# A change to a kernel

A Trainium2 kernel in raw Bass. Each change is traced through the code before it is run; then its result is given, and at the end why.

## The inputs

From the reference program:

~~~python
D_MODEL = 1024
BATCH = 1
SEQ = 512
DEPTH = 2
HEAD_DIM = 64
ROPE_THETA = 10000.0
NORM_EPS = 1e-6
BLOCK = 128
A_HEADS = 6
IDX_HEADS = 8
IDX_DIM = 64
TOPK_MAX = 256
B_GROUPS = ((128, 1), (512, 4), (2048, 16))
B_HEADS_PER_GROUP = 4
B_HEADS = B_HEADS_PER_GROUP * len(B_GROUPS)
C_HEADS = 8
C_KV_HEADS = 2
C_WINDOW = 128
N_BRANCHES = 3
D_FF = 4 * D_MODEL
IN_WIDTHS = (A_HEADS * HEAD_DIM, HEAD_DIM, HEAD_DIM,
             IDX_HEADS * IDX_DIM, IDX_DIM, IDX_HEADS,
             B_HEADS * HEAD_DIM, B_HEADS * HEAD_DIM, B_HEADS * HEAD_DIM,
             C_HEADS * HEAD_DIM, C_KV_HEADS * HEAD_DIM, C_KV_HEADS * HEAD_DIM,
             N_BRANCHES * D_MODEL)
IN_WIDTH = sum(IN_WIDTHS)
SB_HEADS = 4
MLA_HEADS = 4
RWKV_HEADS = 8
SB_WIDTH = SB_HEADS * HEAD_DIM
MLA_WIDTH = MLA_HEADS * HEAD_DIM
RWKV_WIDTH = RWKV_HEADS * HEAD_DIM
MIX_WIDTH = SB_WIDTH + MLA_WIDTH + RWKV_WIDTH
MLA_Q_LORA = 192
MLA_KV_LORA = 128
MLA_NOPE_DIM = 64
MLA_ROPE_DIM = 32
def setup_inputs(seed=0):
    out = dict(first_inputs(seed))
    for name, value in second_inputs(seed + 1).items():
        if name != "x":
            out[name + "_2"] = value
    return out
def setup_inputs(seed=0):
    import zlib
    import numpy as np
    out = dict(_drawn_inputs(seed))
    spreads = {}
    factors = {'idx_k_norm': 3.262,
     'sinks': 8.0,
     'mla_q_norm_2': 8.0,
     'mla_kv_norm_2': 8.0,
     'rwkv_w2_2': 3.809,
     'rwkv_a0_2': 6.695,
     'rwkv_gn_g_2': 8.0,
     'rwkv_gn_b_2': 8.0,
     'ffn_conv_b_2': 8.0}
    for name, (base, spread) in spreads.items():
        noise = np.random.default_rng([zlib.crc32(name.encode()), seed]).standard_normal(out[name].shape)
        drawn = base * np.exp(spread * noise) if base else spread * noise
        out[name] = __import__('jax').numpy.asarray(drawn.astype(out[name].dtype))
    for name, factor in factors.items():
        out[name] = (out[name] * factor).astype(out[name].dtype)
    return out
~~~

## The kernel

This version passes the check below. Parts that the changes do not touch are left out, as marked.

~~~python
from contextlib import ExitStack
import numpy as np
import concourse.bass as bass
from concourse import mybir
F32 = mybir.dt.float32
F32R = mybir.dt.float32r
I32 = mybir.dt.int32
ALU = mybir.AluOpType
ACT = mybir.ActivationFunctionType
AX_X = mybir.AxisListType.X
P = 128
L = 512
D = 1024
DC = D // P
TB = L // P
DEPTH = 2
# ... lines 17 to 29 left out
ROOM = 53208
# ... lines 31 to 41 left out
N_P1 = 33
C1_INV, C1_SIGN, C1_ID, C1_ONE, C1_BLK, C1_CAUSAL, C1_WIN, C1_DIL = 0, 1, 2, 130, 258, 386, 514, 770
C1_DIL16 = C1_DIL + 4 * L
N_C1 = C1_DIL16 + 2 * P
# ... lines 46 to 70 left out
    def up(self, instruction, by=1):
        instruction.then_inc(self.sem, by)
        self.n += by
        return self.sem, self.base + self.n
class Banks:
    def __init__(self, start=0, count=8):
        self.fills, self.at, self.next, self.count = [start] * 8, {}, 0, count
# ... lines 78 to 81 left out
        self.at[name] = (b, self.fills[b], 0)
    def plan_body(self, names, times):
        at = []
        before = list(self.fills)
# ... lines 86 to 94 left out
def build(nc, d, debug=False, stop=None):
    ctx = ExitStack()
    with ctx:
        sems = []
        def sem(name):
            x = ctx.enter_context(nc.semaphore(name))
            sems.append(x)
            return x
        def sb(name, shape, dt=F32):
            return ctx.enter_context(nc.sbuf_tensor(name, shape, dt))
        def place(name, at, *shape, dt=F32):
            n = int(np.prod(shape))
            assert at >= 0 and at + n <= ROOM
            return nc.alloc_sbuf_tensor_at(name, [P, *shape], dt, offset=BASE + 4 * at)
        h = place("h", 0, DC, L)
        cst = place("cst", 4096, 4800)
        prm = place("prm", 8896, 200)
        small = place("small", 9096, 64)
        ctx.enter_context(nc.sbuf_tensor("fence", [P, ROOM], F32))
        ps = ctx.enter_context(nc.psum_tensor("ps", [P, 8, L], F32))
        SHARED = ("rope_arg", "rope_sin", "squared", "root", "normed", "o_kept", "h_ready", "mixed", "w_hi", "w_lo",
                  "sq_used", "u_hi", "u_lo", "m_hi", "ahead", "ln_out", "spread", "turned", "part_hi", "part_lo", "next_hi",
                  "next_lo", "kept_prm", "u_lo_dve")
        EVEN = ("row_min", "exped", "den_ready", "scaled", "scaled_dve", "first_hi", "hidden_kept", "slab_used", "relu_kept", "hid_sq", "q_kept",
# ... lines 119 to 123 left out
        sets = []
        for turn, names in enumerate((SHARED + EVEN, SHARED + ODD)):
            sems = []
            own = [sem(f"{n}_{turn}") for n in ("act_own", "dve_own", "loaded")]
# ... lines 128 to 133 stand in the diff
            nums = [x.num for x in sems]
            assert sorted(nums) == list(range(min(nums), max(nums) + 1))
            sems, full, read, landed, S, act_own, dve_own, loaded = sets[1 if sems is sets[0][0] else 0]
            nc.gpsimd.sem_clear(range(min(nums), max(nums) + 1))
        ident = cst[:, C1_ID:C1_ID + P]
        ones = cst[:, C1_ONE:C1_ONE + P]
        blk = cst[:, C1_BLK:C1_BLK + P]
        causal = cst[:, C1_CAUSAL:C1_CAUSAL + P]
# ... lines 142 to 145 left out
        cos, sin = place("cos", 52184, L)[:, :], place("sin", 52696, L)[:, :]
# ... lines 147 to 154 left out
        def weight_room(tag, at, raws, width=2048, split_at=None):
            raw = place(f"raw_{tag}", at, raws, width)
            hi_at, lo_at = split_at or (at + raws * width, at + (raws + 2) * width)
            hi, lo = place(f"w_hi_{tag}", hi_at, 2, width, dt=F32R), place(f"w_lo_{tag}", lo_at, 2, width, dt=F32R)
# ... lines 159 to 163 left out
        def fetch_ahead(sy, raw, w, k, width):
            for j in range(2):
                sy.dma_start(raw[:, j, 0:width], w[bass.ds(layer, 1), k + j, :, 0:width].rearrange("a p c -> p (a c)"))\
                  .then_inc(S["ahead"], 16)
            sy.wait_ge(S["ahead"], 32)
# ... lines 169 to 172 left out
        def come_ahead(sy):
            for j in range(2):
                sy.sem_inc(landed[j], 16)
        def bank_to_fill(pe, jobs, name, it=None):
# ... lines 177 to 182 left out
        def bank_filled(eng, jobs, name, it=None):
            b, n, per = jobs.at[name]
            eng.wait_ge(full[b], it * per + n if per else n)
            return b
        def read_of(jobs, name, it=None):
# ... lines 188 to 210 left out
        def square_adds(pool, total, sq, count=DC - 1):
# ... lines 212 to 217 left out
        def token_root(act, jobs, name):
            act.wait_ge(*read_of(jobs, name))
            nc.scalar.activation(token_cols, token_cols, ACT.Sqrt).then_inc(S["root"], 1)
        def token_inverse(dve, jobs, name, own, roots=1, eps=1e-6):
            b = bank_filled(dve, jobs, name)
            nc.vector.tensor_scalar(token_cols, ps[:, b, 0:2 * TB:2], 1.0 / D, eps, ALU.mult, ALU.add).then_inc(read[b], 1)
            dve.wait_ge(S["root"], roots)
            dve.wait_ge(*own.up(nc.vector.reciprocal(token_cols, token_cols)))
            nc.vector.tensor_copy(flat[:, :, :], token_cols.unsqueeze(2).to_broadcast([P, TB, P])).then_inc(S["spread"], 1)
# ... lines 227 to 234 left out
        def apply_and_low(dve, gain):
            for c in range(DC):
                nc.vector.scalar_tensor_tensor(normed[:, c, :], h[:, c, :], prm[:, gain + c:gain + c + 1], RSTD, ALU.mult, ALU.mult)\
                  .then_inc(S["normed"], 1)
# ... lines 239 to 248 stand in the diff
        def wait_low(pe, c):
            pe.wait_ge(S["u_lo_dve" if c % 2 else "u_lo"], c // 2 + 1)
        def norm_root(act, jobs, name, r):
            act.wait_ge(*read_of(jobs, name))
            nc.scalar.activation(r, r, ACT.Sqrt).then_inc(S["root"], 1)
# ... lines 254 to 258 left out
        def norm_apply(dve, gain, r, x, dst=None, lo=False):
            for c in range(DC):
                if c >= 4 and dst is None:
                    dve.wait_ge(S["u_lo"], c - 3)
                nc.vector.scalar_tensor_tensor(x[:, c % 4, :] if dst is None else dst[:, c, :], h[:, c, :],
                                               prm[:, gain + c:gain + c + 1], r, ALU.mult, ALU.mult)\
# ... lines 265 to 269 left out
        def split_u_hi(act, x):
            for c in range(DC):
                act.wait_ge(S["normed"], c + 1)
                nc.scalar.activation(u_hi[:, c, :], x[:, c % 4, :], ACT.Copy).then_inc(S["u_hi"], 1)
        def lo_chunk(eng, x, c):
            eng.wait_ge(S["u_hi"], c + 1)
            eng.tensor_tensor(u_lo[:, c, :], x[:, c % 4, :], u_hi[:, c, :].bitcast(F32), ALU.subtract).then_inc(S["u_lo"], 1)
# ... lines 277 to 279 left out
        def split_w_hi(act, W, k, count, width=2048):
            raw, hi, lo = W
            nc.scalar.activation(hi[:, k % 2, 0:width], raw[:, k % raw.shape[1], 0:width], ACT.Copy).then_inc(S["w_hi"], 1)
        def split_w_lo(dve, W, k, count, width=2048):
            raw, hi, lo = W
            dve.wait_ge(S["w_hi"], count)
            nc.vector.tensor_tensor(lo[:, k % 2, 0:width], raw[:, k % raw.shape[1], 0:width],
                                    hi[:, k % 2, 0:width].bitcast(F32), ALU.subtract).then_inc(S["w_lo"], 1)
# ... lines 288 to 300 left out
        def dense_tile(pe, jobs, name, W, k, half, first_wait=None, it=None, x=None, first=0):
            b = bank_to_fill(pe, jobs, name, it)
            x_hi, x_lo = (u_hi, u_lo) if x is None else x
            w_hi, w_lo = (w[:, k % 2, 0:2048].rearrange("p (k c) -> p k c", c=256)[:, :, half * P:(half + 1) * P]
# ... lines 305 to 311 left out
        SLABS = (0, S1_V, S1_V + 3, 2, 3, 4, 12, 1, 5, 6, 7, 8, 9, 10, 11, S1_V + 1, S1_V + 2)
        SHARED_TILE = {T_IK: T_AK, T_CK: T_CK + 1}
        V_WIDTH = (2 * 256 - 56, 2 * 256)
        WA_raw, WA_lo = place("raw_a", 19912, 4, 2048), place("w_lo_a", 19912, 4, 2048, dt=F32R)
# ... lines 316 to 321 stand in the diff
            of = lambda k: d["w1"][layer:layer + 1, k, :, 0:2048].rearrange("a p (k c) -> p (a k) c", c=256)
            if k >= S1_V:
                first = i if i % 2 else i - 1
                to = WA_raw[:, i % 4, :].rearrange("p (k c) -> p k c", c=512)
                rows = slice((i - first) * DC // 2, (i - first + 1) * DC // 2)
                return [(to[:, :, 256 * e:256 * (e + 1)], of(SLABS[first + e])[:, rows, :]) for e in range(2)]
            shared = [(t, o) for t, o in SHARED_TILE.items() if t // 2 == k]
            if not shared:
                return [(to, of(k))]
            t, o = shared[0]
            a, b = t % 2 * P + HD, o % 2 * P
            at = [(slice(0, a), k, slice(0, a)), (slice(a, a + HD), o // 2, slice(b, b + HD)), (slice(a + HD, 256), k, slice(a + HD, 256))]
            return [(to[:, :, x], of(j)[:, :, y]) for x, j, y in at if x.start < x.stop]
        AHEAD_DMAS = 1 + sum(len(w1_pieces(0, i)) for i in range(AHEAD))
        def fetch_next(sy, layer):
            sy.dma_start(prm[:, 0:N_P1], d["prm1"][layer:layer + 1].rearrange("a p c -> p (a c)")).then_inc(S["ahead"], 16)
            for i in range(AHEAD):
                for to, of in w1_pieces(layer, i):
                    sy.dma_start(to, of).then_inc(S["ahead"], 16)
        def next_hi(act, i):
            act.wait_ge(S["ahead"], 16 * AHEAD_DMAS)
            nc.scalar.activation(WA_hi[:, i, :], WA_raw[:, i, :], ACT.Copy).then_inc(S["next_hi"], 1)
        def next_lo(dve, i):
            dve.wait_ge(S["next_hi"], i + 1)
            nc.vector.tensor_tensor(WA_lo[:, i, :], WA_raw[:, i, :], WA_hi[:, i, :].bitcast(F32), ALU.subtract)\
              .then_inc(S["next_lo"], 1)
# ... lines 348 to 352 left out
        def fetch_next2(sy, layer, room):
            sy.wait_ge(S["kept_prm"], 1)
            sy.dma_start(prm[:, 0:N_P2], d["prm2"][layer:layer + 1].rearrange("a p c -> p (a c)")).then_inc(S["ahead"], 16)
            sy.wait_ge(*room)
            for i in range(AHEAD):
                to = WP_raw[:, i, :].rearrange("p (k c) -> p k c", c=256)
                cols = lambda k, at, n: (d["w2"][layer:layer + 1, k, :, 0:2048]
                                         .rearrange("a p (k c) -> p (a k) c", c=256)[:, :, at:at + n])
                if SLABS2[i] == T2_CQ // 2:
                    sy.dma_start(to[:, :, 0:SWAP_TO], cols(T2_CQ // 2, 0, SWAP_TO)).then_inc(S["ahead"], 16)
                    sy.dma_start(to[:, :, SWAP_TO:256], cols(T2_KRS // 2, SWAP_AT, RD)).then_inc(S["ahead"], 16)
                else:
                    sy.dma_start(to, cols(SLABS2[i], 0, 256)).then_inc(S["ahead"], 16)
        def next_hi2(act, i):
            act.wait_ge(S["ahead"], 16 * (AHEAD + 2))
            nc.scalar.activation(WP_hi[:, i, :], WP_raw[:, i, :], ACT.Copy).then_inc(S["next_hi"], 1)
        def next_lo2(dve, i):
            dve.wait_ge(S["next_hi"], i + 1)
            nc.vector.tensor_tensor(WP_lo[:, i, :], WP_raw[:, i, :], WP_hi[:, i, :].bitcast(F32), ALU.subtract)\
              .then_inc(S["next_lo"], 1)
        def last_in(jobs, bank):
            return max((n, name) for name, (b, n, _) in jobs.at.items() if b == bank)[1]
        jobs = Banks()
        jobs.plan("sum")
        with nc.Block() as block:
            @block.sync
# ... lines 379 to 399 stand in the diff
                dve.wait_ge(landed[0], 32)
                inv2pi, magic = float(np.float32(1 / (2 * np.pi))), 12582912.0
                c1 = 6.28125
                c2 = float(np.float32(2 * np.pi - c1))
# ... lines 404 to 406 left out
                t = own.up(nc.vector.tensor_scalar(ikn, swp[:, 1, :], cst[:, C1_INV:C1_INV + 1], None, ALU.mult))
                dve.wait_ge(*t)
                for dst, quarter in ((sin, 0.0), (cos, 0.25)):
# ... lines 410 to 413 left out
                    t = own.up(nc.vector.tensor_scalar(iksq, iksq, magic, None, ALU.subtract))
# ... lines 415 to 418 left out
                    dve.wait_ge(*t)
                    t = own.up(nc.vector.scalar_tensor_tensor(dst, iksq, -c3, dst, ALU.mult, ALU.add))
                    dve.wait_ge(*t)
                    t = own.up(nc.vector.tensor_scalar(dst, dst, float(np.float32(quarter * 2 * np.pi)), 3.1415925,
# ... lines 423 to 446 stand in the diff
            of_slab = lambda k: [t for t in (2 * k, 2 * k + 1) if k < S1_V and t < N_QK and t not in SHARED_TILE.values()]
            TILES = [t for k in SLABS for t in of_slab(k)]
            INDEX = [(b, hp) for b in range(1, TB) for hp in range(IDX_HEADS // 2)]
            INDEX_AT = [4 + i for i in range(len(INDEX))]
# ... lines 451 to 454 left out
            def landings(i):
                return 16 * sum(1 if j < AHEAD else len(w1_pieces(0, j)) for j in range(i % 4, i + 1, 4))
            jobs = Banks(count=6)
            halves = ps[:, 6:8, :]
            for i, k in enumerate(SLABS):
# ... lines 460 to 464 left out
                for t in of_slab(k):
                    jobs.plan(("t", t))
                    n = TILES.index(t)
                    if n in INDEX_AT:
                        b, hp = INDEX[INDEX_AT.index(n)]
                        for e in range(2):
# ... lines 471 to 476 stand in the diff
                    pe.wait_ge(S["slab_lo"], i - FULL_LO + 1)
            def split_a_hi(act, jobs, i):
                if i < len(SLABS):
                    act.wait_ge(landed[i % 4], landings(i))
                    if i - 3 == VPAIR[0]:
                        act.wait_ge(S["v_half"], 1)
                    elif i >= 3:
# ... lines 484 to 489 stand in the diff
                   .then_inc(done, 1)
            with nc.Block() as block:
                @block.sync
                def _(sy, jobs=jobs):
                    come_ahead(sy)
                    for i, k in list(enumerate(SLABS))[AHEAD:]:
                        if i >= 4:
                            b, n, _ = jobs.at[last_of(i - 4)]
# ... lines 498 to 503 stand in the diff
                        bs = [bank_to_fill(pe, jobs, ("t", t)) for t in ts]
                        tiles = [(ps[:, b, :], *(w.rearrange("p (k c) -> p k c", c=256)[:, :, t % 2 * P:(t % 2 + 1) * P]
                                                 for w in (WA_hi[:, i % 3, :], WA_lo[:, i % 4, :]))) for b, t in zip(bs, ts)]
# ... lines 507 to 514 left out
                    def values(i, s):
                        for kh in range(2):
                            slab_ready(pe, i + kh)
                            w_hi, w_lo = (w.rearrange("p (k c) -> p k c", c=512)[:, :, 0:V_WIDTH[s]]
                                          for w in (WA_hi[:, (i + kh) % 3, :], WA_lo[:, (i + kh) % 4, :]))
                            for tb in range(TB):
                                b = bank_to_fill(pe, jobs, ("v", s, tb)) if kh == 0 else jobs.at["v", s, tb][0]
                                tok = slice(tb, L, TB) if s == 1 else slice(tb * P, (tb + 1) * P)
# ... lines 523 to 534 left out
                    def index(b, hp):
                        if b == 1:
                            pe.wait_ge(S["roped"], 1 + TILES.index(T_IQ + hp))
                        for e in range(2):
                            bank = bank_to_fill(pe, jobs, ("index", b, 2 * hp + e))
                            r = slice(HD * e, HD * e + HD)
# ... lines 541 to 551 left out
                                tile(i, t)
                            n = TILES.index(t)
                            if n in INDEX_AT:
                                index(*INDEX[INDEX_AT.index(n)])
# ... lines 556 to 562 stand in the diff
                        if i >= 2:
                            act.wait_ge(S["roped"], i - 1)
                        for q in range(4):
                            o = q ^ 1
                            nc.scalar.activation(halves[32 * q:32 * q + 32, i % 2, :], src[32 * o:32 * o + 32, :],
                                                 ACT.Copy).then_inc(S["swapped"], 1)
# ... lines 569 to 576 left out
                    for i, k in enumerate(SLABS):
                        if i in VPAIR:
# ... lines 579 to 584 left out
                            for tb in range(TB):
                                b = bank_filled(act, jobs, ("v", s, tb))
                                if s == 1:
                                    nc.scalar.activation(bv[:, tb, 256:768], ps[:, b, :], ACT.Copy).then_inc(read[b], 1)
                                else:
                                    at = 256
                                    nc.scalar.activation(bv[:, tb, 0:256], ps[:, b, 0:256], ACT.Copy)
                                    nc.scalar.activation(av[:, tb, :], ps[:, b, at:at + HD], ACT.Copy)
                                    nc.scalar.activation(cv[:, tb, :], ps[:, b, at + HD:at + 3 * HD], ACT.Copy)
                                    nc.scalar.activation(iw[:, tb, :], ps[:, b, at + 3 * HD:at + 3 * HD + IDX_HEADS], ACT.Copy,
# ... lines 595 to 608 left out
                                if n - 1 in INDEX_AT:
                                    index(*INDEX[INDEX_AT.index(n - 1)])
                            split_a_hi(act, jobs, i + 3)
                @block.gpsimd
# ... lines 613 to 624 stand in the diff
                    nc.vector.tensor_copy(ikn, ps[:, b, :]).then_inc(read[b], 1)
                    def rope(i, t, src, done):
                        dve.wait_ge(S["swapped"], 4 * (i + 1))
                        nc.vector.tensor_tensor(qk[:, t, :], src, cos, ALU.mult).then_inc(*done[:2])
                        dve.wait_ge(*own.up(nc.vector.tensor_tensor(halves[:, i % 2, :], halves[:, i % 2, :], sin, ALU.mult)))
                        dve.wait_ge(done[0], done[2])
                        if t in SHARED_TILE:
                            lower, upper = slice(0, HD), slice(HD, P)
                            for to, row, frm in ((SHARED_TILE[t], upper, upper), (SHARED_TILE[t], lower, upper), (t, upper, lower)):
                                dve.wait_ge(*own.up(nc.vector.tensor_tensor(qk[row, to, :], qk[frm, t, :], halves[frm, i % 2, :],
# ... lines 635 to 663 left out
                    def topk():
                        for b in range(1, TB):
                            row = score[:, b - 1, 0:(b + 1) * P]
                            for _ in range(TOPK // 8):
                                yield b
                                dve.wait_ge(*own.up(nc.vector.max(out=small[:, 32:40], in_=row)))
                                dve.wait_ge(*own.up(nc.vector.match_replace(out=row, in_to_replace=small[:, 32:40],
# ... lines 671 to 727 left out
            def half(hd):
# ... lines 729 to 736 left out
            def turn_done(eng, jobs, k):
                bank, n, _ = jobs.at["pt", k, len(turned(k)) - 1]
                eng.wait_ge(full[bank], n)
            with nc.Block() as block:
                @block.sync
                def _(sy, jobs=jobs):
                    last_b = max(k for k, unit in enumerate(units) if unit[0] == "B")
                    for e in range(2):
                        bank, n, _ = jobs.at["logits", last_b, 1, e]
                        sy.wait_ge(full[bank], n)
                    fetch_ahead(sy, WC[0], d["w1"], S1_MERGE, SLOT)
# ... lines 748 to 817 left out
                def pt_copy(eng, jobs, k, part):
                    bank = bank_filled(eng, jobs, ("pt", k, part))
                    if k >= 2:
                        b, m, _ = jobs.at["o", k - 2]
                        eng.wait_ge(full[b], m)
# ... lines 823 to 827 left out
                def _(act, jobs=jobs):
                    for s0, s1, s2, s3, s4 in steps():
# ... lines 830 to 838 left out
                        if s4 is not None:
# ... lines 840 to 842 left out
                            nc.scalar.activation(o_hi[:, tile, cols], ps[:, bank, 0:P], ACT.Copy).then_inc(S["o_kept"], 1)
                        if s2 == len(units) - 4:
                            act.wait_ge(S["ahead"], 32)
                            nc.scalar.activation(WC[1][:, 0, 0:FIRST], WC[0][:, 0, 0:FIRST], ACT.Copy).then_inc(S["first_hi"], 1)
                        if s2 is not None and not pt_by_dve(s2):
                            for part in range(len(turned(s2))):
                                bank, dst, src = pt_copy(act, jobs, s2, part)
                                nc.scalar.activation(dst, src, ACT.Copy).then_inc(read[bank], 1)
                @block.gpsimd
                def _(pool, jobs=jobs):
                    for k, unit in enumerate(units):
                        if k in BY_DVE:
                            continue
                        x, w = exps(k)
                        pool.wait_ge(S["den_ready"], k + 1)
                        before = [j for j in range(k) if units[j][0] == "B"]
                        if unit[0] == "B" and len(before) >= 2:
                            turn_done(pool, jobs, before[-2])
                        for e in range(2):
                            dst, src = (wide[:, wide_at(k), e, :], ident) if unit[0] == "B" else (x[:, e, 0:w], x[:, e, 0:w])
                            nc.gpsimd.tensor_scalar(dst, src, per_unit(INV_AT, k)[:, e:e + 1], None, ALU.mult)\
                              .then_inc(S["scaled"], 1)
                @block.vector
                def _(dve, jobs=jobs):
                    own = Signal(dve_own)
                    dve.wait_ge(*own.up(nc.vector.tensor_scalar(prm[:, P1_NSINK:P1_NSINK + C_HEADS],
                                                                prm[:, P1_SINK:P1_SINK + C_HEADS], -1.0, None, ALU.mult)))
                    for s0, s1, s2, s3, s4 in steps():
                        if s0 is not None:
# ... lines 872 to 898 left out
                            elif br == "C":
                                sink = slice(2 * j, 2 * j + 2)
                                dve.wait_ge(*own.up(nc.vector.tensor_tensor(mn, part0, prm[:, P1_NSINK:P1_NSINK + C_HEADS][:, sink],
# ... lines 902 to 906 left out
                        if s4 is not None:
# ... lines 908 to 911 left out
                            nc.vector.tensor_tensor(o_lo[:, tile, cols], ps[:, bank, 0:P], o_hi[:, tile, cols].bitcast(F32),
                                                    ALU.subtract).then_inc(read[bank], 1)
# ... lines 914 to 917 left out
                        if s1 is not None:
# ... lines 919 to 930 left out
                            if k == len(units) - 1:
                                dve.wait_ge(S["first_hi"], 1)
# ... lines 933 to 947 left out
            with nc.Block() as block:
                @block.sync
                def _(sy, jobs=jobs):
                    def fetch(k, j):
                        sy.dma_start(WC[0][:, j, :], d["w1"][bass.ds(layer, 1), bass.ds(k, 1)].rearrange("a b p c -> p (a b c)"))\
                          .then_inc(landed[j], 16)
                    banks_counted(sy)
                    come_ahead(sy)
                    with sy.Fori(1, N_C // 2) as it:
                        for j in range(2):
                            sy.wait_ge(S["w_lo"], it * 2 + (j - 1))
                            fetch(it * 2 + (S1_MERGE + j), j)
                    sy.wait_ge(S["w_lo"], N_C)
                    fetch_ahead(sy, WF[0], d["w1"], S1_UP, 2048)
# ... lines 962 to 995 left out
                def _(act, jobs=jobs):
                    act.wait_ge(landed[0], 16)
                    nc.scalar.activation(WC[1][:, 0, FIRST:SLOT], WC[0][:, 0, FIRST:SLOT], ACT.Copy).then_inc(S["w_hi"], 1)
                    act.wait_ge(landed[1], 16)
                    split_w_hi(act, WC, 1, 2, SLOT)
                    with act.Fori(0, DC // 2) as it:
                        for q in range(2):
                            act.wait_ge(S["gated"], it * 2 + (q + 1))
                            for j in range(3):
                                b = bank_filled(act, jobs, ("gate", q, j), it)
                                nc.scalar.activation(gate[:, j, :], ps[:, b, :], ACT.Sigmoid).then_inc(read[b], 1)
                                if j == 1:
                                    act.wait_ge(landed[0], it * 32 + 16 * (q + 2))
                                    split_w_hi(act, WC, 0, None, SLOT)
                            act.wait_ge(S["gated"], it * 2 + (q + 2))
                            nc.scalar.activation(m_hi[:, bass.ds(it * 2 + q, 1), :].rearrange("p a c -> p (a c)"), gtmp[:, 0, :],
                                                 ACT.Copy).then_inc(S["m_hi"], 1)
                            act.wait_ge(landed[1], it * 32 + 16 * (q + 2))
# ... lines 1014 to 1021 left out
                    for k in range(2, N_WO):
                        act.wait_ge(landed[k % 2], 16 * ((N_MERGE + k) // 2 + 1))
# ... lines 1024 to 1028 left out
                    act.wait_ge(S["ahead"], 16 * AHEAD)
# ... lines 1030 to 1034 left out
                def _(pool):
                    square_adds(pool, sq_sum, four)
                @block.vector
                def _(dve, jobs=jobs):
# ... lines 1039 to 1041 left out
                    nc.vector.tensor_tensor(WC[2][:, 0, FIRST:SLOT], WC[0][:, 0, FIRST:SLOT], WC[1][:, 0, FIRST:SLOT].bitcast(F32),
                                            ALU.subtract).then_inc(S["w_lo"], 1)
                    split_w_lo(dve, WC, 1, 2, SLOT)
                    with dve.Fori(0, DC // 2) as it:
                        for q in range(2):
# ... lines 1047 to 1057 left out
                            nc.vector.tensor_tensor(gtmp[:, 0, :], gtmp[:, 0, :], gtmp[:, 1, :], ALU.add).then_inc(dve_own, 1)
                            dve.wait_ge(*read_of(jobs, ("branch", q, 2), it))
                            dve.wait_ge(dve_own, it * 2 + (q + 1))
# ... lines 1061 to 1095 left out
            with nc.Block() as block:
                @block.sync
                def _(sy, jobs=jobs):
                    def fetch(k, j):
                        sy.dma_start(WF[0][:, j, :], d["w1"][bass.ds(layer, 1), bass.ds(k, 1), :, 0:2048]
                                     .rearrange("a b p c -> p (a b c)")).then_inc(landed[j], 16)
                    banks_counted(sy)
                    sy.sem_inc(S["slab_used"], 1)
                    come_ahead(sy)
                    with sy.Fori(1, NS) as it:
                        for j in range(2):
                            sy.wait_ge(S["w_lo"], it * 2 + (j - 1))
                            fetch(it * 2 + (S1_UP + j), j)
                    room = S["slab_used"], 1 + (HF // 2 - 1) + (5 if layer < DEPTH - 1 else 6)
                    if layer < DEPTH - 1:
                        sy.wait_ge(S["normed"], DC)
                        sy.wait_ge(*room)
                        fetch_next(sy, layer + 1)
                    else:
                        for c in (slice(0, C1_ID), slice(C2_CAUSAL, C2_SIN)):
                            sy.dma_start(cst[:, c], d["cst2"][:, c]).then_inc(loaded, 16)
                        for to, frm in ((slice(0, 96), slice(0, 96)), (slice(96, P), slice(64, 96))):
                            sy.dma_start(cst[to, C2_SIN:N_C2], d["cst2"][frm, C2_SIN:N_C2]).then_inc(loaded, 16)
                        fetch_next2(sy, 0, room)
# ... lines 1120 to 1131 left out
                            dense_tile(pe, jobs, ("up", t), WF, t // 2, t % 2, it=hf)
# ... lines 1133 to 1167 left out
                def slab_done(eng, jobs, k, hf):
                    if k == -2:
                        eng.wait_ge(S["slab_used"], hf * (HF // 2 - 1) + 1)
                    elif k == -1:
                        for b in range(8):
                            eng.wait_ge(full[b], hf * per_half[b] + before[b])
                    elif k < HF // 2:
                        b, n, per = jobs.at["up", 2 * k + 1]
                        eng.wait_ge(full[b], hf * per + n)
                    else:
                        eng.wait_ge(S["slab_used"], hf * (HF // 2 - 1) + (k - HF // 2 + 2))
                @block.scalar
                def _(act, jobs=jobs):
                    act.sem_inc(S["w_hi"], AHEAD)
                    for hf in range(2):
                        def split(k):
                            if AHEAD * (hf == 0) <= k < NS:
                                act.wait_ge(landed[k % 2], hf * (8 * NS) + 16 * (k // 2 + 1))
# ... lines 1186 to 1191 left out
                        for t in range(HF):
# ... lines 1193 to 1196 left out
                            nc.scalar.activation(hid_hi[:, row(t), :], hid[:, t % 2, :], ACT.Copy).then_inc(S["m_hi"], 1)
# ... lines 1198 to 1209 left out
                def _(pool):
                    pool.sem_inc(S["w_lo"], AHEAD)
                    for c in range(0, DC, 2):
                        low_part(pool, nc.gpsimd, c, S["u_lo"])
                    for hf in range(2):
                        for k in range(AHEAD * (hf == 0), NS):
                            pool.wait_ge(S["w_hi"], hf * NS + (k + 1))
                            nc.gpsimd.tensor_tensor(WF[2][:, k % 2, :], WF[0][:, k % 2, :], WF[1][:, k % 2, :].bitcast(F32),
                                                    ALU.subtract).then_inc(S["w_lo"], 1)
                    if layer == DEPTH - 1:
                        pool.wait_ge(S["w_lo"], 2 * NS)
                        pool.wait_ge(loaded, 64)
                        for c in (C2_RW, C2_RW + P, C2_ND, C2_NO, C2_NDT):
                            nc.gpsimd.tensor_copy(cst[HD:P, c:c + HD], cst[HD:P, c + HD:c + P])
                        i4 = cst[:, C2_I4:C2_I4 + 512].rearrange("p (k b c) -> p k b c", b=2, c=HD)
                        nc.gpsimd.tensor_copy(i4[0:HD, :, 1, :], i4[0:HD, :, 0, :])
                        nc.gpsimd.tensor_copy(i4[HD:P, :, 0, :], i4[HD:P, :, 1, :]).then_inc(S["k_ready"], 1)
                        pool.wait_ge(S["k_ready"], 1)
                    square_adds(pool, sq_sum, squares8, DC - 2)
# ... lines 1229 to 1279 left out
        before = place("before", 15304, PAIRS, L)[:, :, :]
# ... lines 1281 to 1288 left out
        def shifted_low(eng, ops, c, done):
            eng.wait_ge(S["ln_out"], c + 1)
            ops.tensor_tensor(u_lo[:, c, :], h[:, c, :], u_hi[:, c, :].bitcast(F32), ALU.subtract).then_inc(done, 1)
        for layer in range(DEPTH):
# ... lines 1293 to 1322 left out
            with nc.Block() as block:
                @block.sync
                def _(sy, jobs=jobs):
                    come_ahead(sy)
                    for i, k in list(enumerate((*SLABS, S2_V)))[AHEAD:]:
                        if i >= 3:
                            b, n, _ = jobs.at[last_tile(i - 3)]
                            sy.wait_ge(full[b], n)
                        sy.dma_start(WP_raw[:, i % 3, :],
                                     d["w2"][bass.ds(layer, 1), k, :, 0:2048].rearrange("a p c -> p (a c)"))\
                          .then_inc(landed[i % 3], 16)
                        if i == 2:
                            sy.dma_start(lora, d["w2"][bass.ds(layer, 1), S2_LORA, :, 0:1024].rearrange("a p c -> p (a c)"))\
                              .then_inc(S["lora_landed"], 16)
                        if i == 3:
                            mla = d["w2"][layer, S2_MLA]
                            for kt in range(2):
                                up = mla[:, 2 * MLA_HEADS * QW * kt:2 * MLA_HEADS * QW * (kt + 1)]\
                                    .rearrange("p (s h c) -> p s h c", s=2, c=QW)
                                sy.dma_start(uq[:, kt, :, 0:QW], up[:, 0]).then_inc(landed[3], 16)
                                sy.dma_start(uq[:, kt, :, QW:P], up[:, 1, :, NOPE:QW]).then_inc(landed[3], 16)
                            sy.dma_start(ukv, mla[:, 4 * MLA_HEADS * QW:4 * MLA_HEADS * QW + 512]).then_inc(landed[3], 16)
                    sy.wait_ge(landed[3], 5 * 16)
                @block.tensor
                def _(pe, jobs=jobs):
                    for n, t in enumerate(TILES):
# ... lines 1349 to 1369 left out
                        if n == SUM_AT[1]:
                            b = bank_to_fill(pe, jobs, "ckv_sum")
                            pe.wait_ge(S["mla_squared"], 3)
                            nc.tensor.matmul(ps[:, b, :], ones, msq[:, 2, :], start=True, stop=True).then_inc(full[b], 1)
# ... lines 1374 to 1399 left out
                def _(act, jobs=jobs):
                    def split(i):
                        if i <= len(SLABS):
                            act.wait_ge(landed[i % 3], 16 * (i // 3 + 1))
# ... lines 1404 to 1406 left out
                            nc.scalar.activation(WP_hi[:, i % 2, :], WP_raw[:, i % 3, :], ACT.Copy).then_inc(S["w_hi"], 1)
                    act.sem_inc(S["w_hi"], AHEAD)
                    for c in range(DC):
                        act.wait_ge(S["normed"], c + 1)
                        for dst, done in ((u_hi, "u_hi"), (h, "ln_out")):
                            nc.scalar.activation(dst[:, c, :], h[:, c, :], ACT.Identity,
                                                 bias=small[:, NORM_SHIFT + c:NORM_SHIFT + c + 1]).then_inc(S[done], 1)
                            act.wait_ge(S["u_hi"], c + 1)
                    act.wait_ge(S["prm_ready"], 1)
                    for n, t in enumerate(TILES):
                        b = bank_filled(act, jobs, ("t", t))
                        if t < T2_RW:
                            dst = [sbqk[:, 0, :], sbqk[:, 1, :], sbqk[:, 2, :], sbqk[:, 3, :], cq[:, 0, :], cq[:, 1, :],
                                   ckv][t]
                            nc.scalar.activation(dst, ps[:, b, :], ACT.Copy).then_inc(read[b], 1)
# ... lines 1422 to 1450 left out
                        if n in ROOT_AT:
                            i = ROOT_AT.index(n)
                            act.wait_ge(*read_of(jobs, ("cq_sum", "ckv_sum")[i]))
                            nc.scalar.activation(mrs[:, 2 * i, :], mrs[:, 2 * i, :], ACT.Sqrt).then_inc(S["root"], 1)
# ... lines 1455 to 1462 left out
                def _(pool):
                    for c in range(0, DC, 2):
                        shifted_low(pool, nc.gpsimd, c, S["u_lo"])
                    for i in [i for i in range(AHEAD, len(SLABS) + 1) if i != HALF + 1]:
                        pool.wait_ge(S["w_hi"], i + 1)
                        nc.gpsimd.tensor_tensor(WP_lo[:, i % 3, :], WP_raw[:, i % 3, :], WP_hi[:, i % 2, :].bitcast(F32),
                                                ALU.subtract).then_inc(S["slab_lo"], 1)
# ... lines 1470 to 2085 left out
                def _(sy, jobs=jobs):
                    b, n, _ = jobs.at["y", NCH - 3]
                    sy.wait_ge(full[b], n)
                    fetch_ahead(sy, W2[0], d["w2"], S2_WO, 2048)
# ... lines 2090 to 2153 left out
                def _(pool, jobs=jobs):
                    nc.gpsimd.memset(state[0], 0.0).then_inc(S["state_ready"], 1)
                    for g in range(-1, NR + 1):
                        for s in range(len(SOLVE)):
                            if s == 1 and g + 1 < NR:
                                pool.wait_ge(*read_of(jobs, ("ba", g + 1)))
                                nc.gpsimd.tensor_tensor(T("q1", g + 1), i4, T("ndt", g + 1), ALU.subtract).then_inc(S["nd_ready"], 1)
                            for step in FLOW.get((g, s), ()):
                                flow_pool(pool, jobs, *step)
                    for step in LAST:
                        flow_pool(pool, jobs, *step)
# ... lines 2165 to 2403 left out
                            dense_tile(pe, jobs, ("up", j), W2, j, 1, it=it)
# ... lines 2405 to 2408 left out
                        dense_tile(pe, jobs, ("up", f"t{j}"), W2, j, 1)
# ... lines 2410 to 2615 left out
            def _(dve):
                for c in range(DC):
                    apply_kept(c)
            @block.scalar
            def _(act):
                for c in range(DC):
                    act.wait_ge(S["normed"], c + 1)
                    nc.scalar.activation(h[:, c, :], h[:, c, :], ACT.Identity, bias=small[:, NORM_SHIFT + c:NORM_SHIFT + c + 1])\
                      .then_inc(S["ln_out"], 1)
            @block.sync
            def _(sy):
                for c in range(DC):
                    sy.wait_ge(S["ln_out"], c + 1)
                    sy.dma_start(d["out"][c], h[:, c, :]).then_inc(stored, 16)
                sy.wait_ge(stored, 16 * DC)
# ... lines 2631 to 2635 left out
def _padded(x, width=SLOT):
# ... lines 2637 to 2658 left out
    for half in range(2):
# ... lines 2660 to 2731 left out
def layout(x):
# ... lines 2733 to 2740 left out
    prm = np.zeros((DEPTH, P, N_P1), np.float32)
    for l in range(DEPTH):
        prm[l, :, P1_ATTN:P1_ATTN + 8] = _columns(f("attn_norm")[l])
        prm[l, :, P1_MLP:P1_MLP + 8] = _columns(f("mlp_norm")[l])
        prm[l, :, P1_IK] = np.tile(f("idx_k_norm")[l], 2)
# ... lines 2746 to 2752 left out
    prm = np.zeros((DEPTH, P, N_P2), np.float32)
    for l in range(DEPTH):
        for n, at in (("rwkv_mu", P2_MU), ("rwkv_w0", P2_W0), ("rwkv_a0", P2_A0), ("rwkv_k_k", P2_KK), ("rwkv_k_a", P2_KA),
                      ("rwkv_r_k", P2_RK), ("rwkv_gn_g", P2_GNG), ("rwkv_gn_b", P2_GNB), ("mla_kv_norm", P2_KVN),
                      ("ln1_g", P2_LN1G), ("ln1_b", P2_LN1B), ("ln2_g", P2_LN2G), ("ln2_b", P2_LN2B),
                      ("ffn_conv_w", P2_CW), ("ffn_conv_b", P2_CB)):
# ... lines 2759 to 2777 left out
~~~

## The check

Each version is built for the chip and then run in the instruction-level simulator with its race detector on. The run must end, and the outputs must be finite and agree with the reference within bounds. A version can fail by a data race, a semaphore race, a deadlock, NaN or inf, wrong values, a read of memory that it has not written, or a refusal by the build. The simulator fills memory that was never written with NaN and refuses most reads of bytes that still belong to an earlier tile.

## Change 1, to the kernel above

~~~diff
--- before.py
+++ after.py
@@ -128,6 +128,7 @@
             sets.append((sems, [sem(f"bank{b}_full_{turn}") for b in range(8)], [sem(f"bank{b}_read_{turn}") for b in range(8)],
                          [sem(f"raw{i}_landed_{turn}") for i in range(4)], {n: sem(f"{n}_{turn}") for n in names}, *own))
         stored = sem("stored")
+        second_slab, late_cst = (ctx.enter_context(nc.semaphore(n)) for n in ("second_slab", "late_cst"))
         sems, full, read, landed, S, act_own, dve_own, loaded = sets[0]
         def close_block():
             nonlocal sems, full, read, landed, S, act_own, dve_own, loaded
@@ -239,10 +240,12 @@
                 if c % 2 == 0 and c > 0:
                     low_part(dve, nc.vector, c - 1, S["u_lo_dve"])
             low_part(dve, nc.vector, DC - 1, S["u_lo_dve"])
-        def split_normed(act):
+        def split_normed(act, behind={}):
             for c in range(DC):
                 act.wait_ge(S["normed"], c + 1)
                 nc.scalar.activation(u_hi[:, c, :], normed[:, c, :], ACT.Copy).then_inc(S["u_hi"], 1)
+                if c in behind:
+                    behind[c]()
         def low_part(eng, ops, c, done):
             eng.wait_ge(S["u_hi"], c + 1)
             ops.tensor_tensor(u_lo[:, c, :], normed[:, c, :], u_hi[:, c, :].bitcast(F32), ALU.subtract).then_inc(done, 1)
@@ -316,6 +319,7 @@
         WA_hi = place("w_hi_a", 28104, 3, 2048, dt=F32R)
         AHEAD = 2
         squares8 = place("squares8", 13256, DC, L)
+        calm = place("calm", 9160, L)[:, :]
         def w1_pieces(layer, i):
             k = SLABS[i]
             to = WA_raw[:, i % 4, :].rearrange("p (k c) -> p k c", c=256)
@@ -379,21 +383,37 @@
             def _(sy):
                 sy.dma_start(swp[:, 0, :].bitcast(I32), d["pos"]).then_inc(landed[0], 16)
                 sy.dma_start(cst[:, 0:C1_ID], d["cst1"][:, 0:C1_ID]).then_inc(landed[0], 16)
+                sy.dma_start(cst[:, C1_ID:C1_CAUSAL], d["cst1"][:, C1_ID:C1_CAUSAL]).then_inc(landed[1], 16)
                 for c in range(DC):
-                    sy.dma_start(h[:, c, :], d["x"][c]).then_inc(loaded, 16)
-                sy.dma_start(cst[:, C1_ID:C1_CAUSAL], d["cst1"][:, C1_ID:C1_CAUSAL]).then_inc(landed[1], 16)
-                fetch_next(sy, 0)
-                sy.dma_start(cst[:, C1_CAUSAL:N_C1], d["cst1"][:, C1_CAUSAL:N_C1]).then_inc(landed[2], 16)
-                sy.wait_ge(landed[2], 16)
+                    sy.dma_start(h[:, c, :], d["x"][c]).then_inc(loaded if c < DC // 2 else landed[2], 16)
+                sy.dma_start(prm[:, 0:N_P1], d["prm1"][0:1].rearrange("a p c -> p (a c)")).then_inc(S["ahead"], 16)
+                for to, of in w1_pieces(0, 0):
+                    sy.dma_start(to, of).then_inc(landed[3], 16)
+                for to, of in w1_pieces(0, 1):
+                    sy.dma_start(to, of).then_inc(second_slab, 16)
+                sy.dma_start(cst[:, C1_CAUSAL:N_C1], d["cst1"][:, C1_CAUSAL:N_C1]).then_inc(late_cst, 16)
+                sy.wait_ge(S["ahead"], 16)
+            def rows_of_first(half):
+                return slice(1024 * half, 1024 * (half + 1))
             @block.tensor
             def _(pe, jobs=jobs):
+                def idle_products(count, width):
+                    for _ in range(count):
+                        nc.tensor.matmul(ps[:, 6, 0:width], calm[:, 0:P], calm[:, 0:width], start=True, stop=True)
                 b = bank_to_fill(pe, jobs, "sum")
+                pe.wait_ge(S["part_lo"], 1)
+                idle_products(4, L)
                 pe.wait_ge(landed[1], 16)
                 for c in range(DC):
                     pe.wait_ge(S["squared"], c + 1)
                     m = token_sum(pe, b, c, squares8[:, c, :])
                 m.then_inc(full[b], 1)
+                idle_products(5, L // 2)
                 token_turn(pe)
+                idle_products(3, L // 2)
+            @block.gpsimd
+            def _(pool):
+                nc.gpsimd.memset(calm, 0.0).then_inc(S["part_lo"], 1)
             @block.vector
             def _(dve, jobs=jobs):
                 own = Signal(dve_own)
@@ -423,24 +443,37 @@
                                                        ALU.add, ALU.min))
                     dve.wait_ge(*t)
                     nc.vector.tensor_scalar(dst, dst, -3.1415925, None, ALU.max).then_inc(S["rope_arg"], 1)
-                for i in range(AHEAD):
-                    next_lo(dve, i)
-                token_inverse(dve, jobs, "sum", own)
+                def first_lo(half):
+                    at = rows_of_first(half)
+                    dve.wait_ge(S["next_hi"], half + 1)
+                    nc.vector.tensor_tensor(WA_lo[:, 0, at], WA_raw[:, 0, at], WA_hi[:, 0, at].bitcast(F32), ALU.subtract)\
+                      .then_inc(S["next_lo"], 1)
                 dve.wait_ge(S["rope_sin"], 2)
                 nc.vector.tensor_scalar(sin, sin, cst[:, C1_SIGN:C1_SIGN + 1], None, ALU.mult).then_inc(dve_own, 1)
+                first_lo(0)
+                token_inverse(dve, jobs, "sum", own)
+                first_lo(1)
             @block.scalar
             def _(act, jobs=jobs):
                 def wave(n, dst):
                     act.wait_ge(S["rope_arg"], n + 1)
                     nc.scalar.activation(dst, dst, ACT.Sin).then_inc(S["rope_sin"], 1)
-                wave(0, sin)
-                act.wait_ge(loaded, 16 * DC)
+                def first_hi(half):
+                    at = rows_of_first(half)
+                    nc.scalar.activation(WA_hi[:, 0, at], WA_raw[:, 0, at], ACT.Copy).then_inc(S["next_hi"], 1)
                 for c in range(DC):
+                    if c == DC // 2:
+                        wave(0, sin)
+                    if c % (DC // 2) == 0:
+                        act.wait_ge(loaded if c == 0 else landed[2], 16 * DC // 2)
                     nc.scalar.activation(squares8[:, c, :], h[:, c, :], ACT.Square).then_inc(S["squared"], 1)
                 wave(1, cos)
-                for i in range(AHEAD):
-                    next_hi(act, i)
+                act.wait_ge(landed[1], 16)
+                nc.scalar.activation(small[:, 40:41], ones[:, 0:1], ACT.Sqrt)
+                act.wait_ge(landed[3], 16 * len(w1_pieces(0, 0)))
+                first_hi(0)
                 token_root(act, jobs, "sum")
+                first_hi(1)
         close_block()
         for layer in range(DEPTH):
             VPAIR = [i for i, k in enumerate(SLABS) if k >= S1_V][0::2]
@@ -471,6 +504,8 @@
                             jobs.plan(("index", b, 2 * hp + e))
             rel = four[:, 2:4, :]
             def slab_ready(pe, i):
+                if layer == 0 and i == 1:
+                    pe.wait_ge(S["part_lo"], 2)
                 if AHEAD <= i < FULL_LO:
                     pe.wait_ge(S["w_lo"], i - AHEAD + 1)
                 elif i >= FULL_LO:
@@ -484,6 +519,15 @@
                         b, n, _ = jobs.at[last_of(i - 3)]
                         act.wait_ge(full[b], n)
                     nc.scalar.activation(WA_hi[:, i % 3, :], WA_raw[:, i % 4, :], ACT.Copy).then_inc(S["w_hi"], 1)
+            def second_hi(act, half):
+                at = slice(1024 * half, 1024 * (half + 1))
+                act.wait_ge(second_slab, 16 * len(w1_pieces(0, 1)))
+                nc.scalar.activation(WA_hi[:, 1, at], WA_raw[:, 1, at], ACT.Copy).then_inc(S["part_hi"], 1)
+            def second_lo(eng, half):
+                at = slice(1024 * half, 1024 * (half + 1))
+                eng.wait_ge(S["part_hi"], half + 1)
+                eng.tensor_tensor(WA_lo[:, 1, at], WA_raw[:, 1, at], WA_hi[:, 1, at].bitcast(F32), ALU.subtract)\
+                   .then_inc(S["part_lo"], 1)
             def split_a_lo(eng, i, done):
                 eng.wait_ge(S["w_hi"], i + 1)
                 eng.tensor_tensor(WA_lo[:, i % 4, :], WA_raw[:, i % 4, :], WA_hi[:, i % 3, :].bitcast(F32), ALU.subtract)\
@@ -498,6 +542,8 @@
                             sy.wait_ge(full[b], n)
                         for to, of in w1_pieces(layer, i):
                             sy.dma_start(to, of).then_inc(landed[i % 4], 16)
+                    if layer == 0:
+                        sy.wait_ge(late_cst, 16)
                 @block.tensor
                 def _(pe, jobs=jobs):
                     def tile(i, *ts):
@@ -556,7 +602,7 @@
                 @block.scalar
                 def _(act, jobs=jobs):
                     act.sem_inc(S["w_hi"], AHEAD)
-                    split_normed(act)
+                    split_normed(act, {3: lambda: second_hi(act, 0), 5: lambda: second_hi(act, 1)} if layer == 0 else {})
                     for i in range(AHEAD, FULL_LO):
                         split_a_hi(act, jobs, i)
                     def swap(i, src):
@@ -613,12 +659,17 @@
                 def _(pool):
                     for c in range(0, DC, 2):
                         low_part(pool, nc.gpsimd, c, S["u_lo"])
+                    if layer == 0:
+                        second_lo(nc.gpsimd, 0)
                     for i in range(FULL_LO, len(SLABS)):
                         split_a_lo(nc.gpsimd, i, S["slab_lo"])
                 @block.vector
                 def _(dve, jobs=jobs):
                     own = Signal(dve_own)
                     apply_and_low(dve, P1_ATTN)
+                    if layer == 0:
+                        second_lo(nc.vector, 1)
+                        dve.wait_ge(late_cst, 16)
                     for i in range(AHEAD, FULL_LO):
                         split_a_lo(nc.vector, i, S["w_lo"])
                     b = bank_filled(dve, jobs, ("t", 0))
~~~

### Trace

1. The hunks in order.
   - Semaphores `second_slab` and `late_cst` are allocated outside `sem()`.
   - `split_normed` gains `behind`.
   - `calm` is placed at 9160..9672.
   - Opening sync: DMA order and semaphores change (`loaded`, `landed[1..3]`, `S["ahead"]`, `second_slab`, `late_cst`).
   - Opening PE: idle matmuls into bank 6. Opening Pool: a memset of `calm`.
   - Opening DVE: `first_lo` halves, and the sign multiply of `sin` moves ahead of `token_inverse`.
   - Opening ACT: squares in two groups, a one-column Sqrt into `small[:, 40:41]`, `first_hi` halves.
   - Layer block: `slab_ready` waits `part_lo`, plus `second_hi`, `second_lo` and waits on `late_cst`.

2. New semaphores. `close_block` clears from `min(nums)` to `max(nums)` over a set's list. `sem("stored")` appends to the list of turn 1. The two new ones bypass `sem()` and are allocated after it, so they lie outside both ranges. Their DMAs may still be in flight at the clear without losing counts. Each is waited for only at layer 0.

3. DMA counts in the opening block. `h[0..3]` raise `loaded` to 64, and `16 * DC // 2` is 64. `h[4..7]` raise `landed[2]` to 64, and ACT waits for 64 at c = 4. The first slab's pieces are all counted on `landed[3]` and waited for in full. `prm` brings `ahead` to 16, which sync waits for. `landed[1]` carries one DMA, waited for at 16 by PE and ACT. Every wait asks for the full total, so no partial landing passes, in line with the Trainium skill's DMA page, which says only the full 16 means all data landed.

4. `calm`. Pool's memset writes it and raises `part_lo` to 1; PE waits for 1 before the first idle matmul. Every idle matmul reads columns 0:512 at most. Four of width 512, five of 256 and three of 256 all start in bank 6, at most 2 KiB each. "sum" is the first plan of a fresh `Banks()`. Where `token_turn` writes, and what else lies at 9160 in this block, is in left-out lines; no printed line shows a clash.

5. ACT order. c = 0..3 square, then `wave(0, sin)` waits `rope_arg` 1, then c = 4..7, then `wave(1, cos)` waits 2. DVE raises `rope_arg` without needing ACT, so no cycle forms. Whether `swp` shares space with `squares8`, now written before the first wave, is in left-out lines. The Sqrt reads `ones` after `landed[1]`. The place of `token_cols` relative to column 40 is not printed.

6. Does the new interleaving deadlock? ACT: `first_hi(0)`, `token_root`, `first_hi(1)`. DVE: waits `rope_sin` 2, multiplies, `first_lo(0)` waits `next_hi` 1, `token_inverse` reads the sum and raises `read`, waits `root` 1, then `first_lo(1)` waits `next_hi` 2. Each wait is fed by an earlier instruction of the other queue. It closes.

7. In-place split: `WA_raw` and `WA_lo` share 19912. `first_lo` subtracts columns 0:1024, then 1024:2048, each after its `first_hi` half. The other half's reads touch other columns, so the halves do not disturb one another.

8. DVE's own counter, which the moved multiply touches. `Signal.up` adds the increment to the instruction, adds 1 to `self.n` and returns `base + n`. The moved line is `nc.vector.tensor_scalar(sin, ...).then_inc(dve_own, 1)`: it raises the hardware semaphore and leaves `own.n` alone. Formerly `token_inverse(dve, jobs, "sum", own)` ran first and this multiply was the last DVE instruction, so no later `own` wait depended on agreement.

9. Values now. Call the count after the rope arguments N, with `own.n` = N. The multiply takes `dve_own` to N+1; `own.n` stays N. `first_lo(0)` raises `next_lo`, not `dve_own`. In `token_inverse`, `tensor_scalar` raises `read[b]`; the wait on `root` follows; then `dve.wait_ge(*own.up(nc.vector.reciprocal(token_cols, token_cols)))` sets `own.n` to N+1 and waits for N+1. The reciprocal itself will bring the semaphore to N+2.

10. Can N+1 already be there before the reciprocal completes? The multiply was issued before `first_lo(0)` and before the PE/ACT round trip through `read` and `root`, so its increment arrives long before. Even on the closest schedule that increment alone meets the threshold. The wait therefore holds nothing back for the reciprocal.

11. The next instruction is `nc.vector.tensor_copy(flat[:, :, :], token_cols.unsqueeze(2)...)`, which reads the four columns the reciprocal writes. No DVE instruction and no other effective wait separates the two. Does queue order suffice? The Trainium skill's VectorE page says the DRAIN does not make a same-engine read-after-write safe and that a semaphore or an intervening op each remove the stale read. The read and the write of `token_cols` stay unordered. The first `first_lo(1)` comes only after the copy, so it does not help.

12. Remaining places. In the layer block `part_hi` reaches 1 and 2 on ACT behind chunks 3 and 5; `second_lo` runs on Pool for half 0 and on DVE for half 1, giving `part_lo` 2, which PE awaits before slab 1. DVE's `apply_and_low` needs `u_hi` chunks, some of which ACT supplies after `second_hi`; `second_slab` comes from DMAs already issued. No cycle. In this block PE waits on `part_lo` only before slab 1. `late_cst` is waited for by DVE and by sync before block end; whether another engine reads the causal constants earlier rests on left-out lines.

13. Weighing. The slip in `dve_own` occurs on every schedule in the opening block, before any layer runs. The wait is met deterministically by the earlier multiply, so what a detector would meet is the uncovered read of `token_cols` after the reciprocal. A semaphore-race report is less apt, since both increments come from one ordered engine. Stale roots could also give wrong values, but the unordered access is met first. The forecast is a data race.

Verdict before the run: it fails with a data race (chance of passing: 7 in 100).

### Result

The version failed with a data race.

~~~text
RaceCondition: Single-core race (core 0)
READ(small_52) without proper synchronization with prior op WRITE(small_52) which is DVE instruction #22, but this READ is only synchronized with DVE instructions through #21.
Prior Instruction I-221 : DVE Reciprocal wait:S[root_0]>=1 out=[dt.float32@small_52_set+44:[[64, 128], [1, 4]]] in=[dt.float32@small_52_set+44:[[64, 128], [1, 4]]]  update:S[dve_own_0]++1
Current Instruction I-223 : DVE TensorCopy wait:S[dve_own_0]>=17 out=[dt.float32@flat_81_set:[[512, 128], [1, 512]]] in=[dt.float32@small_52_set+44:[[64, 128], [1, 4], [0, 128]]]  update:S[spread_0]++1
~~~

## Trying a fix

Steps 8 to 11 found it. Message: I-223, the TensorCopy reading small_52 at +44, waits for dve_own_0 >= 17, which the moved sin multiply already supplies, so Reciprocal I-221 (DVE #22) stays uncovered. Counting the multiply through own.up makes that wait 18 and keeps the new order.

~~~diff
--- before.py
+++ after.py
@@ -450,5 +450,5 @@
                       .then_inc(S["next_lo"], 1)
                 dve.wait_ge(S["rope_sin"], 2)
-                nc.vector.tensor_scalar(sin, sin, cst[:, C1_SIGN:C1_SIGN + 1], None, ALU.mult).then_inc(dve_own, 1)
+                own.up(nc.vector.tensor_scalar(sin, sin, cst[:, C1_SIGN:C1_SIGN + 1], None, ALU.mult))
                 first_lo(0)
                 token_inverse(dve, jobs, "sum", own)
~~~

The multiply still raises dve_own once, but own.n now follows it, so the copy waits for 18, which only the reciprocal's own increment completes. No wait is added between engines and no total changes, so no deadlock follows. What remains is a second fault hidden behind the first: space shared in left-out lines, the late constants, or the halves of slab 1. The printed counts for those close, so passing is likely. Chance of passing: 85 in 100.

The patched version passed the check.

The run confirms that counting the multiply through `own.up` lifts the copy's wait above the count that the multiply brings `dve_own` to; the check then found no second fault, though the patched version was not run on a chip. The patch cures the fault and gives up no part of the change: the multiply stays ahead of `token_inverse`, and no instruction waits on its new count directly. The other hunks passed together with it; none was tested alone.

## Why change 1 failed

A software counter gives a sound threshold only if it counts every increment of its semaphore that can land before the ones the wait is meant for. Before the change the bare `then_inc` came after `token_inverse`, as the last vector instruction of the block, so no later `own` wait used the stale count. The same-engine rule is from the Trainium skill's VectorE page, which measured stale reads on trn2. A chip could therefore copy unfinished inverse roots (likely, not run).

The trace in hindsight. The forecast was right, and steps 8 to 11 decided it: they hold, from the raw increment through the early-met wait to the unordered copy. The doubt in step 5 about `token_cols` against column 40 is settled: the message places it at columns 44 to 47, clear of the one-column Sqrt output. Steps 4, 5 and 12 left open the use of address 9160, the place of `swp` and early reads of the causal constants, which rest on left-out lines. The patched version keeps those parts unchanged and passed, so the check raised nothing against them; that settles nothing for a chip.

To carry over. When an instruction that raises a counted semaphore by a bare `then_inc` is moved ahead of waits computed by a software counter such as `own.up`, recount each later threshold and see whether the moved increment can stand in for the one that the wait is meant for.
